# A change to a kernel

A Trainium2 kernel in raw Bass. Each change is traced through the code before it is run; then its result is given, and at the end why.

## The inputs

From the reference program:

~~~python
D_MODEL = 1024
BATCH = 1
SEQ = 2048
DEPTH = 1
D_MIX = D_MODEL
D_A = D_MIX // 4
D_B = D_MIX // 4
D_C = D_MIX // 2
A_HEADS = 4
A_HEAD_DIM = D_A // A_HEADS
SGU_CHUNK = 128
CONV_WIDTH = 31
C_HEADS = 4
C_HEAD_DIM = D_C // C_HEADS
HGRN_CHUNK = 64
LN_EPS = 1e-5
DEEPNORM_ALPHA = (2 * DEPTH) ** 0.25
DEEPNORM_BETA = (8 * DEPTH) ** -0.25
SPLIT_SIZES = (D_A, D_A, D_A, D_B, D_B, D_B, D_C, D_C, D_C, D_C)
D_IN = 3 * D_A + 3 * D_B + 4 * D_C
_first_inputs = first_inputs
_narrow_inputs = first_inputs
D_MIX_2 = D_MODEL
POOL_WINDOWS = (2, 4, 8, 16)
N_POOL_GROUPS = len(POOL_WINDOWS)
POOL_WIDTH = D_MIX_2 // 4
POOL_GROUP = POOL_WIDTH // N_POOL_GROUPS
DIFF_WIDTH = D_MIX_2 // 2
DIFF_HEAD_DIM = 64
DIFF_HEADS = DIFF_WIDTH // (2 * DIFF_HEAD_DIM)
SB_WIDTH = D_MIX_2 - POOL_WIDTH - DIFF_WIDTH
SB_HEAD_DIM = 64
SB_HEADS = SB_WIDTH // SB_HEAD_DIM
D_IN_2 = POOL_WIDTH + 3 * DIFF_WIDTH + 3 * SB_WIDTH
D_FF = -(-(8 * D_MODEL) // (3 * 256)) * 256
Q_BLOCK = 128
def setup_inputs(seed=0):
    out = dict(first_inputs(seed))
    for name, value in second_inputs(seed + 1).items():
        if name != "x":
            out[name + "_2"] = value
    return out
def setup_inputs(seed=0):
    import zlib
    import numpy as np
    out = dict(_drawn_inputs(seed))
    spreads = {}
    factors = {'lam_q2_2': 64.0, 'lam_k2_2': 64.0}
    for name, (base, spread) in spreads.items():
        noise = np.random.default_rng([zlib.crc32(name.encode()), seed]).standard_normal(out[name].shape)
        drawn = base * np.exp(spread * noise) if base else spread * noise
        out[name] = __import__('jax').numpy.asarray(drawn.astype(out[name].dtype))
    for name, factor in factors.items():
        out[name] = (out[name] * factor).astype(out[name].dtype)
    return out
~~~

## The kernel

This version passes the check below. Parts that the changes do not touch are left out, as marked.

~~~python
import itertools
from contextlib import ExitStack
import concourse.bass as bass
from concourse import mybir
import numpy as np
ACT = mybir.ActivationFunctionType
ALU = mybir.AluOpType
AX = mybir.AxisListType
F32 = mybir.dt.float32
F32R = mybir.dt.float32r
BF16 = mybir.dt.bfloat16
I32 = mybir.dt.int32
S, D, T, F = 2048, 1024, 1024, 2816
ALPHA = 2.0 ** 0.25
BIG = 1e30
PAR = {}
_n = 0
for _name, _w in (("conv_w", 62), ("conv_b", 2), ("conv_g", 2), ("conv_bb", 2), ("hg_g", 4), ("hg_lb", 4),
                  ("sgu_g", 2), ("pool_s", 2), ("diff_g", 1), ("sb_g", 1), ("invcnt", 32), ("hmask", 192),
                  ("ident", 128), ("pool_w", 256)):
    PAR[_name] = (_n, _n + _w)
    _n += _w
NPAR = _n
# ... lines 24 to 32 left out
UNITS = ["s0", "s1", "d0", "d1", "d2", "d3"]
LEVELS = (0, 1, 2, 4, 8, 16)
XPOS = [2, 3, 6, 7, 0, 1, 4, 5]
SHARED = {name: sem for sem, names in (
# ... lines 37 to 57 left out
class Tally:
    def __init__(self, make):
        self.make, self.sem, self.value, self.n, self.met, self.counted = make, {}, {}, {}, {}, False
    def up(self, name, *key, by=1):
        sem = SHARED.get(name, name)
        if sem not in self.sem:
            self.sem[sem] = self.make(sem)
        self.n[sem] = self.n.get(sem, 0) + by
        if self.counted:
            assert self.value[name, key] == self.n[sem], (name, key)
        else:
            assert (name, key) not in self.value, (name, key)
            self.value[name, key] = self.n[sem]
        return self.sem[sem], by
    def at(self, name, *key):
        if not self.counted:
            return None, 1
        return self.sem[SHARED.get(name, name)], self.value[name, key]
    def new(self, engine, marks):
        best = {}
        for name, *key in marks if self.counted else ():
            sem = engine, SHARED.get(name, name)
            value = self.value[name, tuple(key)]
            if value > max(best.get(sem, (0,))[0], self.met.get(sem, 0)):
                best[sem] = value, (name, *key)
        self.met.update((sem, value) for sem, (value, _) in best.items())
        return [mark for _, mark in best.values()]
class Counting:
    def then_inc(self, sem, by):
        return self
    def wait_ge(self, sem, value):
        return self
    def _work(self, *a, **k):
        return self
# ... lines 92 to 95 left out
    def __init__(self, ap=None, name=None, free=()):
        self.ap, self.name, self.free = ap, name, free
def take(place):
    while place.free is None:
        yield False
    free, place.free = place.free, None
    return list(free)
def take_all(*places):
    frees = []
    for place in places:
        frees.append((yield from take(place)))
    return frees
def grab(place):
    assert place.free is not None
    free, place.free = place.free, None
    return list(free)
def weave(*threads):
    live = [[g, n] for g, n in threads]
    idle = 0
    while live:
        moved = False
        for it in list(live):
            for _ in range(it[1]):
                try:
# ... lines 120 to 128 left out
def build(nc, xt, xr, w1, wo1, w2, wo2, wgu, wd, rep, par, sgu_t, lam, masks, rows, out):
    ctx = ExitStack()
    sb = lambda name, shape, off, dt=F32: nc.alloc_sbuf_tensor_at(name, [128] + shape, dt, offset=off)
    tally = Tally(lambda name: ctx.enter_context(nc.semaphore("s_" + name)))
    up, at, new = tally.up, tally.at, tally.new
    C0 = 1152
    off = C0
    R0 = C0 + 10752
    def const(name, shape, dt=F32):
        nonlocal off
        made = sb(name, shape, off, dt)
        off += -(-int(np.prod(shape)) * (2 if dt == BF16 else 4) // 32) * 32
        return made
    PT = const("par", [NPAR])
    pc = lambda name, i=0, n=None: PT[:, PAR[name][0] + i:(PAR[name][0] + i + n if n else PAR[name][1])]
    WT = const("sgu_wt", [4, 128])
    BIAS2 = const("bias2", [2, 128])
    IDB = const("identb", [128], BF16)
    MC = const("mask_c", [128], BF16)
    MS = const("mask_s", [128], BF16)
    STATE = const("state", [4, 128])
    CH = const("conv_hist", [2, 30])
    PH = const("pool_hist", [2, 15])
    LB = const("lb", [4])
    OML = const("oml", [4])
    DG = const("dg", [1])
    MHALF = const("mhalf", [1])
    NLAM = const("nlam", [1])
    ST1 = const("st1", [8, 6])
    ST2 = const("st2", [8, 2])
    RS = const("rs", [16])
    SS = const("ss", [16])
    NB = const("nb", [12, 2, 2])
    NBM = const("nbm", [12, 2])
    LS = const("ls", [12, 2])
    RLS = const("rls", [12, 4])
    US = const("us", [2, 16])
    UR = const("ur", [2, 16])
    assert off <= R0, off
    IDF = pc("ident")
    RING = 3
    RH = sb("ring_hi", [RING, 1024], R0, F32R)
    RL = sb("ring_lo", [RING, 1024], R0 + 12288, F32R)
    RAW = sb("ring_raw", [3, 1024], R0 + 24576)
    A0 = R0 + 36864
    B0 = A0 + 65536
    W0 = B0 + 65536
    AH = sb("a_hi", [8, 1024], A0, F32R)
    AL = sb("a_lo", [8, 1024], A0 + 32768, F32R)
    BH = sb("b_hi", [8, 1024], B0, F32R)
    BL = sb("b_lo", [8, 1024], B0 + 32768, F32R)
    IB = [sb(f"ib{i}", [8, 256], W0 + 8192 * i) for i in range(2)]
    FB = [sb(f"fb{i}", [1024], W0 + 16384 + 12288 * i) for i in range(2)]
    QB = [sb(f"qb{i}", [1024], W0 + 20480 + 12288 * i) for i in range(2)]
    GB = [sb(f"gb{i}", [1024], W0 + 24576 + 12288 * i) for i in range(2)]
    KB = sb("kb", [1024], W0 + 40960)
    STL = sb("stl", [8, 32], W0 + 45056)
    GT = sb("gt", [512], W0 + 46080)
    SCT = sb("sct", [8, 128], B0)
    KT = sb("kt", [8, 128], B0 + 4096)
    TB = sb("tb", [1024], B0 + 32768)
    SBUF = sb("sstate", [8, 128], B0 + 32768 + 4096)
    HC = [sb(f"hc{i}", [1054], B0 + 20480 + 4224 * i) for i in range(2)]
    CT = sb("ct", [8, 256], B0 + 32768 + 20480)
    CS = sb("cs", [512], B0 + 32768 + 28672)
    CY = sb("cy", [512], B0 + 32768 + 30720)
    ACC = [sb(f"acc{i}", [1024], B0 + 8192 + 4096 * i) for i in range(2)]
    BG = [sb(f"bg{i}", [1024], B0 + 32768 + 8192 + 4096 * i) for i in range(2)]
    XR = sb("xres", [8, 1024], W0)
    HT1 = [sb(f"htmp{i}", [1024], o) for i, o in enumerate((W0 + 32768, A0, A0 + 32768))]
    REP = [sb(f"rep{i}", [1024], W0 + 36864 + 4096 * i) for i in range(3)]
    SH = [sb(f"sh{i}", [1024], A0 + 8192 + 8192 * i, F32R) for i in range(3)]
    SL = [sb(f"sl{i}", [1024], A0 + 12288 + 8192 * i, F32R) for i in range(3)]
    SLP = [sb(f"sl_p{i}", [1024], A0 + 12288 + 8192 * i) for i in range(3)]
    VST = sb("vst", [2, 8, 128], A0 + 40960)
    PX = [sb(f"px{i}", [1039], A0 + 49152 + 4160 * i) for i in range(3)]
    UB = (W0, B0)
    UK = [sb(f"uk{i}", [2, 2048], UB[i], F32R) for i in range(2)]
    UV = [sb(f"uv{i}", [16, 128], UB[i] + 16384) for i in range(2)]
    UQ = [sb(f"uq{i}", [2, 2, 512], (W0 + 24576, R0)[i], F32R) for i in range(2)]
    ROWS_B = ([sb(f"rowa{i}", [2048], B0 + 24576 + 8192 * i) for i in range(4)],
              [sb(f"rowb{i}", [2048], (B0 + 57344, W0 + 32768, W0 + 40960)[i]) for i in range(3)])
    ROWS_A = ([sb(f"rowc{i}", [1024], B0 + 24576 + 4096 * i) for i in range(6)],
              [sb(f"rowd{i}", [1024], W0 + 32768 + 4096 * i) for i in range(4)])
    UVS = sb("uv_shifted", [16, 128], W0 + 40960)
    ORAW = [sb(f"oraw{i}", [8, 128], R0 + 8192 + 4096 * i) for i in range(2)]
    ATS = [sb(f"ats{i}", [512], R0 + 8192 + 2048 * i) for i in range(8)]
    wo_at = [[W0, W0 + 8192, B0 + 49152, W0 + 24576, W0 + 16384, B0 + 40960, B0 + 24576, B0 + 32768],
             [W0, W0 + 8192, W0 + 24576, W0 + 16384] + [B0 + 24576 + 8192 * i for i in range(4)]]
    WO = [[(sb(f"wo_h{hf}{k}", [1024], o, F32R), sb(f"wo_l{hf}{k}", [1024], o + 4096, F32R))
# ... lines 219 to 222 left out
    AFH = sb("af_hi", [2, 1024], B0 + 24576, F32R)
    AFL = sb("af_lo", [2, 1024], B0 + 32768, F32R)
    WD = [(sb(f"wd_hi{i}", [1024], B0 + 40960 + 8192 * i, F32R), sb(f"wd_lo{i}", [1024], B0 + 45056 + 8192 * i, F32R))
          for i in range(2)]
    TF = [(sb(f"tf_hi{i}", [4, 512], W0 + 16384 * i, F32R), sb(f"tf_lo{i}", [4, 512], W0 + 16384 * i + 8192, F32R))
          for i in range(3)]
    TF.append((sb("tf_hi3", [4, 512], A0 + 49152, F32R), sb("tf_lo3", [4, 512], A0 + 57344, F32R)))
    JUNK = sb("junk", [1024], W0 + 40960)
    FG = sb("fg", [1024], W0 + 45056)
    RHF, RLF = ([sb(f"{n}{i}", [1024], R0 + o + 4096 * i) for i in range(RING)] for n, o in (("rhf", 0), ("rlf", 12288)))
    AHP, ALP = sb("a_hi_p", [8, 1024], A0), sb("a_lo_p", [8, 1024], A0 + 32768)
    AFHP, AFLP = sb("af_hi_p", [2, 1024], B0 + 24576), sb("af_lo_p", [2, 1024], B0 + 32768)
    TFP = [(sb(f"tf_hi_p{i}", [4, 512], W0 + 16384 * i), sb(f"tf_lo_p{i}", [4, 512], W0 + 16384 * i + 8192))
           for i in range(3)]
    TFP.append((sb("tf_hi_p3", [4, 512], A0 + 49152), sb("tf_lo_p3", [4, 512], A0 + 57344)))
    XRAW = [[sb(f"xraw{hf}{i}", [1024], (B0 + 32768, W0)[hf] + 4096 * i) for i in range(8)] for hf in range(2)]
    TMPC = sb("tmpc", [256], W0)
    LAMT = sb("lamt", [4, 64], W0 + 1024)
    ROWT = sb("rowt", [768], W0 + 2048)
    ONES = sb("ones", [128], W0 + 8192)
    RW = sb("rw", [512], W0 + 9216)
    LJ = sb("lj", [64], W0 + 12288)
    SM = sb("sm", [32], W0 + 13312)
    PSALL = ctx.enter_context(nc.psum_tensor("ps", [128, 4096], F32))
    PS = [PSALL[:, 512 * i:512 * i + 512] for i in range(8)]
    x1s = nc.dram_tensor("x1_scr", [16, 128, 1024], F32, kind="Internal").ap()
    ksc = nc.dram_tensor("k_scr", [6, 2, 128, 2048], F32, kind="Internal").ap()
    qsc = nc.dram_tensor("q_scr", [6, 2, 128, 1024], F32, kind="Internal").ap()
    vsc = nc.dram_tensor("v_scr", [6, 128, 16, 128], F32, kind="Internal").ap()
    f32 = lambda ap: ap.bitcast(F32)
    lo_, hi_ = slice(0, 512), slice(512, 1024)
    FORMS = [{"b11": (BH[:, 0:4, lo_], BL[:, 0:4, lo_]), "b21": (BH[:, 4:8, lo_], BL[:, 4:8, lo_]),
# ... lines 255 to 259 left out
    PLAIN = [{"t1": TFP[3], "t2": TFP[0], "t3": TFP[1], "t4": TFP[2]},
             {"t1": (AHP[:, 0:4, hi_], ALP[:, 0:4, hi_]), "t2": TFP[0], "t3": TFP[1], "t4": TFP[2]}]
    PLAN = []
    emit = lambda *step: PLAN.append(step)
    BK = [Place() for _ in range(8)]
    jobs, where = [], {}
    def job(name, src, dst=None, gate=None, eng=("pool", "pool"), raw=None, wide=False, pair=0):
        where[name] = len(jobs)
        jobs.append(dict(name=name, src=src, dst=dst, gate=gate, eng=eng, raw=raw, wide=wide, pair=pair, done=None, forms=[]))
# ... lines 269 to 272 left out
        s.free = None
# ... lines 274 to 295 left out
    def lower():
        while half:
            n = half.pop(0)
            j = jobs[n]
            emit("lower", n)
            j["done"] = ("lo_" + j["eng"][1], n)
            j["raw"].free = [j["done"]]
# ... lines 303 to 357 left out
    def narrow():
        if not wide["back"]:
            z, f = wide["z"], wide["forms"]
            wide["back"] = [(z[2], [wide["u"], wide["v"], wide["raw"]]), (z[0], f[0:2]), (z[1], f[2:4])]
            ptr["ring"] = z[2]
        while wide["back"] and all(s.free is not None for s in wide["back"][0][1]):
            i, part = wide["back"].pop(0)
            ring[i].free = [m for s in part for m in s.free]
        if not wide["back"]:
            wide["forms"] = None
# ... lines 368 to 388 left out
    def getform(name, k, ahead=4):
        n = where[name]
        while len(jobs[n]["forms"]) <= k:
            if not split_next():
                yield False
        for _ in range(ahead):
            if not split_next():
                break
    def get(name, ahead=2):
        n = where[name]
        while ptr["split"] <= n:
            if not split_next():
                yield False
        while ptr["split"] < min(len(jobs), n + ahead + 1):
            if not split_next():
                break
        if jobs[n]["done"] is None:
            lower()
        return jobs[n]
    for hf in range(2):
        nb = 0
        for i, name in enumerate(ORDER1):
            for p in range(2 if name in ("i0", "i1", "av0") else 1):
                job(f"w1{hf}{name}{p}", w1[nb])
                nb += 1
            if i < 2:
                for kp in range(4 if hf == 0 else 8 * i):
                    c, kp = (i, kp) if hf == 0 else divmod(kp, 4)
                    job(f"x{hf}{c}{kp}", xt[hf, c, kp],
                        (AH[:, 2 * kp:2 * kp + 2, 512 * c:512 * c + 512], AL[:, 2 * kp:2 * kp + 2, 512 * c:512 * c + 512]),
                        f"x{hf}", ("act", "dve") + ("later",) * hf, xraw[hf][4 * c + kp])
        for k, row in enumerate(ROWS1):
            job(f"wo1{hf}{k}", wo1[row], (AH[:, k, :], AL[:, k, :]) if k else None, f"wo1{hf}",
                ("act", "dve") if k else ("pool", "pool"))
        nb = 0
        for name in ORDER2:
            for p in range(2 if name[1] == "v" else 1):
                m = [i + 1 for q in PAIRS2 for i in range(2) if q[i] == name]
                job(f"w2{hf}{name}{p}", w2[nb], eng=("act", "dve") if name + str(p) == "dv10" else ("pool", "pool"),
                    pair=m[0] if m else 0, wide=bool(m))
                nb += 1
        for k, row in enumerate(ROWS2):
            job(f"wo2{hf}{k}", wo2[row], tuple(x[:, :] for x in WO[hf][k]), f"wo2{hf}{k}", ("act", "dve"))
        for g in range(11):
            for x in range(2):
                for m in range(2):
                    a, b = (x, m) if g == 0 else (m, x)
                    job(f"gu{hf}{g}{x}{m}", wgu[4 * g + 2 * a + b], pair=m + 1 if g else 0, wide=True)
            for m in range(2):
                job(f"wd{hf}{g}{m}", wd[2 * g + m], (WD[m][0][:, :], WD[m][1][:, :]), f"wd{hf}{g}",
                    ("act", ("pool", "dve")[m], "later") + ("held",) * bool(g), wide=True)
    gates["x0"] = []
    def late(pre):
        for _ in range(12):
            yield True
        emit("late", 0)
        for _ in range(4):
# ... lines 446 to 454 left out
    def plan_first(hf, pre, ydone, begin):
# ... lines 456 to 458 left out
        FREE = begin["b"]
        fbuf, qbuf, gbuf = ([Place(free=begin["w"]), Place(free=begin["w1"])] for _ in range(3))
        fbuf[1].free = begin["w"]
        ibuf = [Place(free=begin["ib"]), Place(free=begin["ib"])]
        gts = Place(free=begin["gt"])
        def feature(*names):
            for c in range(2):
# ... lines 466 to 510 left out
        def dense1():
            for name in ORDER1:
                if name in ("i0", "i1", "av0"):
                    yield from pair(name, ibuf[1 if name == "i1" else 0])
                elif name in ("ag0", "glu0"):
                    yield from feature(name, {"ag0": "ag1", "glu0": "val0"}[name])
                elif name not in ("val0", "ag1"):
                    yield from feature(name)
            gates[f"wo1{hf}"] = [("dense", hf, "ag1", 1)]
            ydone.add("dense")
# ... lines 521 to 648 left out
        def load():
            while state["load"] < len(loads):
                t, when = loads[state["load"]]
                if not can(when) or when == "start" and "joint" not in state:
                    return
                emit("residual", hf, which, t)
                state["load"] += 1
# ... lines 656 to 734 left out
    def plan_forms(hf, x, can1, can2, marks):
        while not can1():
            yield False
        for z in range(2):
            for i in range(7):
                emit("xform", hf, x, z, i)
                if i == 6:
                    marks.add(("t", z))
                yield True
        while not can2():
            yield False
        for z in range(2):
            for i in range(3):
                emit("xform1", hf, x, z, i)
                if i == 2:
                    marks.add(("t1", z))
                if x:
                    yield True
            if x:
                yield True
    def plan_seven(hf, x, name, key, marks, claim, settled, between=None):
        n = where[name]
        P = lambda p: ("wino", hf, *key, p)
        def prod(p, k, b, free):
            wide["step"] += 1
            yield from getform(name, k)
            f = jobs[n]["forms"][k]
            emit("wino", hf, x, key, p, b, free, f, n, k)
            f["slot"].free = [P(p)]
        b0, b1, b2 = ((wide["turn"] + i) % 3 for i in range(3))
        wide["turn"] += 1
        free = yield from take(BK[b0])
# ... lines 767 to 777 left out
        free = yield from take(BK[b1])
        yield from prod("t4", 1, b1, free)
        yield True
        free = yield from take(BK[b2])
# ... lines 782 to 785 left out
        free = yield from take(BK[3])
# ... lines 787 to 791 left out
        free = yield from take(BK[b2])
# ... lines 793 to 800 left out
        free = yield from take(BK[b0])
# ... lines 802 to 806 left out
        free = yield from take(BK[3])
# ... lines 808 to 810 left out
    def plan_second(hf, env):
# ... lines 812 to 818 left out
        def spilled(name, si):
            stage[si].free = [(f"spill_s{si}", hf, name, 1 if name[1] == "q" else 3)]
            env["sp"][name[1], UNITS.index(name[0] + name[2])] = stage[si].free
        def rows_ready(ts):
            while any(t not in env["hT", 1] for t in ts):
                yield False
# ... lines 825 to 873 left out
        def queries_keys(names):
            at_ = {}
            def claim(m):
                si = next(n_stage) % 3
                held = yield from take(stage[si])
                at_[m] = si
                emit("claim", hf, names, m, si, held)
            def settled():
                if names == PAIRS2[-1]:
                    env["free"] = [("wino_c", hf, names, 1, 0)]
            yield from plan_seven(hf, 0, f"w2{hf}{names[1]}0", (names,), env["marks", 0], claim, settled)
            for m, name in enumerate(names):
                emit("spill_qk", hf, name, at_[m], [("wino_lo", hf, names, m, 0), ("wino_lo", hf, names, m, 1)])
                spilled(name, at_[m])
            yield True
        def dense2():
            while ("last", 1) not in env:
                yield False
            for s in stage + [vst, px]:
                s.free = [("proj", hf, 1, 7, 1)]
            yield from feature(ORDER2[0:3])
            yield from pair("sv0", 1)
            yield from feature(["u1"])
            yield from pair("dv0", 6)
            while ("turned", 1) not in env:
                yield False
            for names in PAIRS2:
                yield from queries_keys(names)
            yield from pair("dv1", 1)
            while "pool" not in env:
                yield False
            env["dense2"] = [("dense", hf, "2dv1", 3), ("pool_lo", hf, 1, 1)]
            env["spilled"] = [m for s in stage + [vst] for m in s.free]
        def pool():
            for j in range(2):
                while not until(f"u{j}", 2):
                    yield False
                emit("pool_sum", hf, j)
                for _ in range(3):
                    yield True
                while ("turned", 1) not in env:
                    yield False
                for c in range(2):
                    free = yield from take(BK[6 + c])
                    emit("pool_mix", hf, j, c, free)
                    BK[6 + c].free = [("pool_lo", hf, j, c)]
                    env["mix"][j, c] = ("pool_lo", hf, j, c)
                yield True
                px.free = [("pool_mm", hf, j, 1), ("pool_hist", hf, j), ("pooled", hf, j)]
            env["pool"] = True
        forms = plan_forms(hf, 0, lambda: ("turned", 1) in env, lambda: "pool" in env, env["marks", 0])
        return [(dense2(), 1), (pool(), 1), (forms, 2)]
    def plan_attention(hf, env):
        kbuf, vbuf, uqs = ([Place(), Place()] for _ in range(3))
        for s in kbuf + vbuf + uqs:
            s.free = None
        loaded = set()
        def kv_loader(what, buf):
            while "free" not in env:
                yield False
            buf[0].free = list(env["free"])
            for u in range(6):
                while any((w, u) not in env["sp"] for w in ("qk" if what == "k" else "v")):
# ... lines 937 to 940 left out
                    emit("load_before", hf, u, [("shifted", hf, u - 1)] if u else env["free"])
                loaded.add((what, u))
                yield True
        def q_loader():
            while "free" not in env:
                yield False
            uqs[0].free = list(env["free"])
            for u in range(6):
                for c in range(2):
                    while any((w, u) not in env["sp"] for w in "qk"):
                        yield False
                    free = yield from take(uqs[c])
                    emit("load_q", hf, u, c, free + env["sp"]["q", u])
                    loaded.add(("q", u, c))
                    yield True
        rows_a, rows_b = ROWS_A if hf == 0 else ROWS_B
        NA, NR = len(rows_a), len(rows_b)
        LV = NA - 1
# ... lines 959 to 971 left out
        def scores(st, r, b):
            n = st["n"]
            width = min(8, n - 8 * b) * 128
            nb = -(-width // 512)
            j = -(-cnt["s"] // nb) * nb % 4
            cnt["s"] = j + nb
            free = list(dict.fromkeys(m for z in range(nb) for m in grab(BK[j + z])))
            emit("scores", hf, st, r, b, j, width, free, row_free[0][st["x"] % NA],
                 row_free[1][st["x"] % NR] if st["kind"] == "d" else [],
                 stat.get(st["x"] - 12, []) if b == 0 else [])
            for z in range(nb):
                BK[j + z].free = [("sig_b", hf, st["x"], b) if st["kind"] == "s" else ("smin", hf, st["x"], r, b)]
            t = [("scores", hf, st["x"], r, b)]
            if b == -(-n // 8) - 1 and st["i"] % 4 == 3 and (r == 0 if st["kind"] == "d" else r == 1):
                uqs[st["i"] // 4].free = t
                if st["i"] == 7:
                    kbuf[st["u"] % 2].free = t
                if st["u"] == 5 and st["i"] == 3:
                    gates[f"wo2{hf}{2 if hf else 3}"] = t
                if st["u"] == 4 and st["i"] == 7:
                    for k in range(2 if hf else 3):
                        gates[f"wo2{hf}{k}"] = t
        def score_units(st):
            nblk = -(-st["n"] // 8)
            if st["kind"] == "s":
                return [lambda b=b: scores(st, st["hh"], b) for b in range(nblk)]
            return [lambda r=r, b=b: scores(st, r, b) for r in (1, 0) for b in range(nblk)]
        def combine(st):
            emit("combine", hf, st)
            row_free[1][st["x"] % NR] = [("attn", hf, st["x"])]
        def stick(st):
            emit("stick", hf, st)
        def tbank():
            cnt["b"] += 1
            return 4 + cnt["b"] % 2
        def slot(st):
            n = 8 if st["kind"] == "s" else 6 if st["u"] == 2 else 4
            for _ in range(n):
                si = 8 - n + cnt["t"] % n
                cnt["t"] += 1
                if used.get(("ats", si), 0) is not None:
                    return si
            assert False, "no place for transposed tiles"
# ... lines 1015 to 1072 left out
        def value_units(st):
            def unit(g):
                transposed(st, g)
                if st["kind"] == "s" and st["hh"] == 0 and waiting:
                    valued()
                while len(waiting) > 2:
                    valued()
            return [lambda g=g: unit(g) for g in range(-(-st["n"] // 4))]
        def norm_heads(st, g, b):
            cs = slice(512 * g, 512 * g + 512)
            o, a = AHP[:, st["mt"], cs], ALP[:, st["mt"], cs]
            emit("heads", hf, st, g, b, a)
            BK[b].free = [("heads", hf, st["u"], g)]
            def back():
                tb = tbank()
                emit("back", hf, st, g, tb, grab(BK[tb]), o, a)
                BK[tb].free = [("back_o", hf, st["u"], g)]
                norm(st, g, o, a)
            tail.append((now[0], back))
        def norm(st, g, o, a):
            u, x = st["u"], st["u"] % 2
            emit("o_norm", hf, st, g, o, a, used.get(("us", x, g), []))
            used["us", x, g] = [("o_normed", hf, u, g)]
            def flip():
                b = tbank()
                emit("flip", hf, st, g, o, b, grab(BK[b]))
                BK[b].free = [("mix_lo", hf, u, g)]
                settle.append((now[0] + 1, (st["mt"], g), ("mix_lo", hf, u, g)))
                used["oraw", x, g] = [("flip", hf, u, g)]
            tail.append((now[0] + (3 if st["kind"] == "d" else 6), flip))
        def attend():
# ... lines 1104 to 1108 left out
            emit("attend", hf, fd + env["dense2"])
            kbuf[1].free = vbuf[1].free = [("dense", hf, "2dv1", 3)]
            uqs[1].free = fd
            N = len(steps)
            for x in range(N + LV):
                now[0] = x
                st = steps[x] if x < N else None
                mid = steps[x - 1] if 0 < x <= N else None
                old = steps[x - LV] if x >= LV else None
                if st:
                    while ("k", st["u"]) not in loaded or ("q", st["u"], st["i"] // 4) not in loaded:
                        yield False
                if x == 3:
                    emit("attend", hf, env["spilled"])
                for u in range(2):
                    if st and x == 6 * u:
                        while ("v", u) not in loaded:
                            yield False
                        emit("differences", hf, u)
# ... lines 1128 to 1147 left out
                if x == N - 1:
                    grab(kbuf[1])
                    env["qk"] = True
                if x > N - 9 and ptr["split"] < where[f"gu{hf}000"]:
# ... lines 1152 to 1175 left out
        afree.free = None
# ... lines 1177 to 1197 left out
        def winograd(g, x, between):
            def claim(m):
                if m == x == 0:
                    emit("claim", hf, (g, x), m, None, (yield from take(afree)))
            yield from plan_seven(hf, 1, f"gu{hf}{g}{x}1", (g, x), marks, claim, lambda: None, between)
            yield True
# ... lines 1204 to 1246 left out
        def ready():
            if ("turned", 2) in env:
                if afree.free is None and "begun" not in env:
                    env["begun"] = True
                    afree.free = []
                return True
            return False
# ... lines 1254 to 1263 left out
    for _ in range(11):
        split_next()
    emit("load_small")
    for hf in range(2):
        ydone = set()
        env = {("hT", 1): set(), ("hT", 2): set(), ("marks", 0): set(), ("marks", 1): set(), "sp": {}, "mix": {},
               ("start", 1): [("sgu_lo", hf, 1, 1)], ("start", 2): [("valued", hf, 63, 2 * hf + 1), ("attn", hf, 63)]}
# ... lines 1271 to 1274 left out
            def __contains__(self, key):
                return key in ydone
# ... lines 1277 to 1285 left out
    def tensor(pe):
        def products(o, pairs, begin=True, end=True):
            for i, (ah, al, bh, bl) in enumerate(pairs):
                pe.matmul(o, ah, bh, start=begin and i == 0, stop=False)
                pe.matmul(o, ah, bl, start=False, stop=False)
                last = pe.matmul(o, al, bh, start=False, stop=end and i == len(pairs) - 1)
            return last
        def turn(o, i):
            return pe.transpose(o, i, IDF[0:i.shape[0], 0:i.shape[0]])
        for kind, *a in PLAN:
# ... lines 1296 to 1308 left out
            elif kind == "dense":
# ... lines 1310 to 1312 left out
                XH, XL = (BH, BL) if name[0] == "2" else (AH, AL)
# ... lines 1314 to 1329 left out
            elif kind == "dense2":
                hf, name, tp, s, b, free, b0, b1 = a
                XH, XL = (BH, BL) if name[0] == "2" else (AH, AL)
# ... lines 1333 to 1465 left out
            elif kind == "joint":
                hf, which, k, free, blk, ready = a
                row = (ROWS1 if which == 1 else ROWS2)[k]
                OH, OL = (BH, BL) if which == 1 else (AH, AL)
# ... lines 1470 to 1482 left out
            elif kind == "tile":
                hf, which, t, n, free, ready = a
                rows_ = ROWS1 if which == 1 else ROWS2
                OH, OL = (BH, BL) if which == 1 else (AH, AL)
# ... lines 1487 to 1523 left out
            elif kind == "pool_mix":
# ... lines 1525 to 1528 left out
                for i in range(2):
                    z = slice(64 * i, 64 * i + 64)
                    t = pe.matmul(PS[6 + c][z, :], pc("pool_w")[z, 128 * j + 64 * i:128 * j + 64 * i + 64],
                                  PX[1 + i][z, o[i] + 512 * c:o[i] + 512 * c + 512], start=True, stop=True)
                t.then_inc(*up("pool_mm", hf, j, c))
            elif kind == "scores":
                hf, st, r, b, j, width, free, _, _, _ = a
                n, u, i, K, Q = st["n"], st["u"], st["i"], UK[st["u"] % 2], UQ[st["i"] // 4]
                for mark in new("pe", free):
                    pe.wait_ge(*at(*mark))
                if b == 0 and i % 4 == 0 and r == (1 if st["kind"] == "d" else st["hh"]):
                    if i == 0:
                        for mark in new("pe", [(f"ld_k{u % 2}", hf, u)]):
                            pe.wait_ge(*at(*mark))
                    for z in range(4):
                        for mark in new("pe", [(f"ld_q{i // 4}{z}", hf, u)]):
                            pe.wait_ge(*at(*mark))
                qs = slice(128 * (i % 4), 128 * (i % 4) + 128)
                for c in range(0, width, 512):
                    ww = min(512, width - c)
                    o = PSALL[:, 512 * j + c:512 * j + c + ww]
                    ks = slice(1024 * b + c, 1024 * b + c + ww)
# ... lines 1551 to 1618 left out
    def shaped(j):
        return j["from"].rearrange("p (a b) -> p a b", a=j["hl"][0].shape[1]) if len(j["hl"][0].shape) == 3 else j["from"]
    def quarter(n, k):
        a, b = jobs[n - 1]["from"], jobs[n]["from"]
        return (a[:, lo_], b[:, hi_], a[:, hi_], a[:, lo_], b[:, lo_], b[:, hi_], a[:, hi_])[k]
    def env_free(hf):
        return [("wino_c", hf, PAIRS2[-1], 1, 0)]
    def env_start(hf, which):
        return [("sgu_lo", hf, 1, 1)] if which == 1 else [("valued", hf, 63, 2 * hf + 1), ("attn", hf, 63)]
    def scalar(act):
        copy = lambda o, i, **k: act.activation(o, i, ACT.Copy, **k)
        stage = {}
        for kind, *a in PLAN:
            if kind == "load_small":
                act.dma_start(PT[:, :], par).then_inc(*up("ld_par", by=16))
                act.dma_start(WT[:, :, :], sgu_t.rearrange("p (h t) -> p h t", h=4)).then_inc(*up("ld_sgu", by=16))
                act.dma_start(TMPC[:, :], masks).then_inc(*up("ld_msk", by=16))
                act.dma_start(LAMT[:, :, :], lam.rearrange("p (h t) -> p h t", h=4)).then_inc(*up("ld_lam", by=16))
                act.dma_start(ROWT[0:1, :], rows).then_inc(*up("ld_row", by=16))
            elif kind == "late" and a[0] == 0:
                for mark in new("act", [("late_dve", "s0")]):
# ... lines 1640 to 1765 left out
            elif kind == "conv_fin":
# ... lines 1767 to 1769 left out
                if i + c:
                    for mark in new("act", [("conv_cy", hf, i if c else 0, 1 - c)]):
                        act.wait_ge(*at(*mark))
                act.activation(CS[:, :], PS[3][:, :], ACT.Silu, scale=pc("conv_g", i, 1), bias=pc("conv_bb", i, 1)).then_inc(
                    *up("conv_silu", hf, i, c))
            elif kind == "residual":
# ... lines 1776 to 1783 left out
                else:
# ... lines 1785 to 1790 left out
                    act.dma_start(XR[:, XPOS[t], :] if which == 1 else XR2[t][:, :],
                                  xr[hf * T + 128 * t:hf * T + 128 * t + 128, :] if which == 1 else x1s[8 * hf + t]
                                  ).then_inc(*up(f"ld_res{t}", hf, which, by=16))
            elif kind == "norm_a":
                hf, which, t, held, _ = a
# ... lines 1796 to 1804 left out
            elif kind == "norm_b":
                hf, which, t = a
                if which == 1:
                    for mark in new("act", [("norm_out", hf, t)]):
                        act.wait_ge(*at(*mark))
                    act.dma_start(x1s[8 * hf + t], HT1[t % 3][:, :]).then_inc(*up(f"spill{t}", hf, by=16))
            elif kind == "turn":
                hf, which, t, _ = a
# ... lines 1813 to 1873 left out
                    act.wait_ge(*at(*mark))
                if tp == 0:
                    for mark in new("act", held):
                        act.wait_ge(*at(*mark))
                copy(VST[:, :, 2 * tp:2 * tp + 2, :].rearrange("p u t d -> p t u d"),
                     PS[b][:, :].rearrange("p (t u d) -> p t u d", t=2, u=2)).then_inc(*up("evac", hf, "2" + name, tp))
            elif kind == "pool_mix":
                hf, j, c, _ = a
                for mark in new("act", [("pool_mm", hf, j, c)]):
                    act.wait_ge(*at(*mark))
                if j + c == 0:
                    for mark in new("act", [("spill7", hf)]):
                        act.wait_ge(*at(*mark))
                act.activation(AH[:, j, 512 * c:512 * c + 512], PS[6 + c][:, :], ACT.Copy, scale=pc("pool_s", j, 1)).then_inc(
                    *up("pool_hi", hf, j, c))
            elif kind == "attend":
# ... lines 1890 to 1892 left out
            elif kind == "scores" and a[1]["kind"] == "s":
                hf, st, r, b, j, width, _, free_a, _, _ = a
                src, sl = PSALL[:, 512 * j:512 * j + width], slice(1024 * b, 1024 * b + width)
                for mark in new("act", free_a + [("scores", hf, st["x"], r, b)]):
                    act.wait_ge(*at(*mark))
                act.activation(st["ra"][:, sl], src, ACT.Sigmoid, scale=-0.125).then_inc(*up("sig_b", hf, st["x"], b))
            elif kind == "exp":
                hf, st, r = a
# ... lines 1901 to 1944 left out
            elif kind == "flip":
# ... lines 1946 to 1948 left out
                act.activation(AH[:, st["mt"], 512 * g:512 * g + 512], PS[b][:, :], ACT.Copy,
                               scale=DG[:, 0:1] if st["kind"] == "d" else pc("sb_g")).then_inc(*up("mix_hi", hf, st["u"], g))
            elif kind == "evac_gu":
                hf, m, c, x, b = a
# ... lines 1953 to 1977 left out
    def vector(dve):
# ... lines 1979 to 2017 left out
        def made(x, key, m, c):
            z = slice(512 * c, 512 * c + 512)
            if x == 0:
                return SLP[stage[m]][:, z]
            return (AFHP if key[1] else AFLP)[:, m, z]
        def finish(hf, x, key, m, c):
            z = slice(512 * c, 512 * c + 512)
            if x and key[1]:
                for mark in new("dve", [("wino_c", hf, *key, m, c), ("silu_g", hf, key[0], m, c)]):
                    dve.wait_ge(*at(*mark))
                tt(AFLP[:, m, z], AFLP[:, m, z], AFHP[:, m, z], ALU.mult).then_inc(*up("gu_mul", hf, key[0], m, c))
        def lower(hf, x, key, m, c):
            z = slice(512 * c, 512 * c + 512)
            if x == 0:
                si = stage[m]
                for mark in new("dve", [("wino_hi", hf, *key, m, c)]):
                    dve.wait_ge(*at(*mark))
                tt(SL[si][:, z], SLP[si][:, z], f32(SH[si][:, z]), ALU.subtract).then_inc(*up("wino_lo", hf, *key, m, c))
            elif key[1]:
                for mark in new("dve", [("af_hi", hf, key[0], m, c)]):
                    dve.wait_ge(*at(*mark))
                tt(AFL[:, m, z], AFLP[:, m, z], f32(AFH[:, m, z]), ALU.subtract).then_inc(*up("af_lo", hf, key[0], m, c))
        for kind, *a in PLAN:
            if kind == "late" and a[0] == 0:
# ... lines 2042 to 2046 left out
                times(DG[:, :], pc("diff_g"), 0.8)
                tt(SM[:, 0:4], pc("hg_lb"), pc("hg_lb"), ALU.subtract).then_inc(*up("late_dve", "s0"))
                stt(LJ[:, :], LAMT[:, 0, :], 1.0, LAMT[:, 1, :], ALU.mult, ALU.mult, accum_out=SM[:, 24:25]).then_inc(
                    *up("late_dve", "la"))
# ... lines 2051 to 2153 left out
            elif kind == "hg_fin":
# ... lines 2155 to 2157 left out
                for g in range(2):
                    cs = slice(512 * g, 512 * g + 512)
                    for mark in new("dve", [("hg_back", hf, h, g)]):
                        dve.wait_ge(*at(*mark))
                    stt(TB[:, cs], PS[(7, 4)[g]][:, :], pc("hg_g", h, 1), GB[h % 2][:, cs], ALU.mult, ALU.mult).then_inc(
                        *up("hg_y", hf, h, g))
                for g in range(2):
# ... lines 2165 to 2199 left out
            elif kind == "sgu_mix":
# ... lines 2201 to 2210 left out
                stt(KB[:, cs].rearrange("p (n t) -> p n t", n=4), PS[6 + j][:, :].rearrange("p (n t) -> p n t", n=4),
                    pc("sgu_g", j, 1), BIAS2[:, j, :].unsqueeze(1).to_broadcast([128, 4, 128]), ALU.mult, ALU.add).then_inc(
                    *up("sgu_m", hf, g, j))
                for mark in new("dve", [("gate", hf, f"ag{j}", g), ("sgu_m", hf, g, j)]):
# ... lines 2215 to 2261 left out
            elif kind == "turn":
                hf, which, t, _ = a
                tc = slice(128 * t, 128 * t + 128)
                OH, OL = (BH, BL) if which == 1 else (AH, AL)
# ... lines 2266 to 2438 left out
            elif kind == "pool_mix":
# ... lines 2440 to 2443 left out
                if j + c == 0:
                    for mark in new("dve", [("spill5", hf)]):
                        dve.wait_ge(*at(*mark))
                stt(AL[:, j, cs], PS[6 + c][:, :], pc("pool_s", j, 1), f32(AH[:, j, cs]), ALU.mult, ALU.subtract).then_inc(
                    *up("pool_lo", hf, j, c))
            elif kind == "attend":
# ... lines 2450 to 2535 left out
        def rsqrt(o, i, mul, eps, name, *key):
            pool.tensor_scalar(o, i, mul, eps, op0=ALU.mult, op1=ALU.add).then_inc(*up(name + "_var", *key))
            for mark in new("pool", [(name + "_var", *key)]):
                pool.wait_ge(*at(*mark))
            tt(o, o, MHALF[:, 0:1].to_broadcast([128, i.shape[1]]), ALU.pow).then_inc(*up(name + "_rs", *key))
# ... lines 2541 to 2764 left out
    def sync(sp):
        for kind, *a in PLAN:
            if kind == "load":
                n, = a
                j = jobs[n]
                for mark in new("sp", j["raw_free"]):
                    sp.wait_ge(*at(*mark))
                sp.dma_start(j["from"], j["src"]).then_inc(*up(j["landed"], n, by=16))
            elif kind == "spill_qk":
                hf, name, si, held = a
# ... lines 2775 to 2777 left out
                for x, s in enumerate((SH[si], SL[si])):
                    if name[1] == "q":
                        sp.dma_start(qsc[u, x], f32(s[:, :])).then_inc(*up(f"spill_s{si}", hf, name, x, by=16))
                    else:
                        for r in range(2):
                            sp.dma_start(ksc[u, r, 64 * x:64 * x + 64, hf * T:hf * T + T], f32(s[64 * r:64 * r + 64, :])
                                         ).then_inc(*up(f"spill_s{si}", hf, name, 2 * x + r, by=16))
            elif kind == "spill_v":
                hf, name, u0 = a
                for mark in new("sp", [("evac", hf, "2" + name, 3)]):
                    sp.wait_ge(*at(*mark))
                for u in range(2):
                    sp.dma_start(vsc[u0 + u, :, 8 * hf:8 * hf + 8, :], VST[:, u, :, :]).then_inc(
                        *up(f"spill_v{u}", hf, name, by=16))
            elif kind in ("load_k", "load_v"):
                hf, u, held = a
# ... lines 2794 to 2796 left out
                if kind == "load_k":
                    sp.dma_start(f32(UK[u % 2][:, :, 0:128 * nt]), ksc[u, :, :, 0:128 * nt].rearrange("r p c -> p r c")
                                 ).then_inc(*up(f"ld_k{u % 2}", hf, u, by=16))
                else:
                    sp.dma_start(UV[u % 2][:, 0:nt, :], vsc[u, :, 0:nt, :]).then_inc(*up(f"ld_v{u % 2}", hf, u, by=16))
            elif kind == "load_before":
                hf, u, held = a
# ... lines 2804 to 2806 left out
                for i, (p0, p1) in enumerate(((1, 113), (113, 128))):
                    sp.dma_start(UVS[p0:p1, 0:nt, :], vsc[u, p0 - 1:p1 - 1, 0:nt, :]).then_inc(*up(f"ld_before{i}", hf, u, by=16))
                sp.dma_start(UVS[0:1, 1:nt, :], vsc[u, 127:128, 0:nt - 1, :]).then_inc(*up("ld_before2", hf, u, by=16))
            elif kind == "load_q":
                hf, u, c, held = a
                for mark in new("sp", held):
                    sp.wait_ge(*at(*mark))
                for r in range(2):
                    for z in range(2):
                        sp.dma_start(f32(UQ[c][64 * z:64 * z + 64, r, :, :]), qsc[
                            u, :, 64 * r:64 * r + 64, 512 * c:512 * c + 512].rearrange("h p c -> p h c")).then_inc(
                            *up(f"ld_q{c}{2 * r + z}", hf, u, by=16))
            elif kind == "load_fg":
                hf, = a
                for mark in new("sp", [("wino", hf, 10, 1, "b22")]):
                    sp.wait_ge(*at(*mark))
                sp.dma_start(FG[:, :], rep[4]).then_inc(*up("ld_fg", hf, by=16))
            elif kind == "out":
                hf, t = a
# ... lines 2826 to 2831 left out
                sp.dma_start(out[hf * T + 128 * t:hf * T + 128 * t + 128, :], XR2[t][:, :]).then_inc(
                    *up(f"st_out{t}", hf, by=16))
        for t in range(8):
            for mark in new("sp", [(f"st_out{t}", 1)]):
# ... lines 2836 to 2845 left out
def tiles(w, order, col, pairs):
    out = []
    for name in order:
        c = 128 * (col[name[:-1]] + int(name[-1]) * (2 if name in pairs else 1))
        if name in pairs:
            b = w[:, c:c + 256].reshape(2, 4, 128, 256).transpose(0, 2, 1, 3).reshape(2, 128, 1024)
            out += [b[0], b[1]]
        else:
            out.append(w[:, c:c + 128].reshape(8, 128, 128).transpose(1, 0, 2).reshape(128, 1024))
    return np.ascontiguousarray(np.stack(out))
def layout(i):
# ... lines 2857 to 2863 left out
    a["w2"] = tiles(f(i["w_in_2"])[0], ORDER2, COL2, ("sv0", "dv0", "dv1"))
# ... lines 2865 to 2873 left out
    def put(name, v):
        p[:, PAR[name][0]:PAR[name][1]] = v
# ... lines 2876 to 2893 left out
    put("hmask", np.tile(np.stack(hm, 1).reshape(32, 192), (4, 1)))
# ... lines 2895 to 2907 left out
NAMES = ["xt", "xr", "w1", "wo1", "w2", "wo2", "wgu", "wd", "rep", "par", "sgu_t", "lam", "masks", "rows"]
def kernel(**inputs):
    import concourse.bacc as bacc
    from concourse.bass_utils import run_bass_kernel_spmd
    nc = bacc.Bacc("TRN2", target_bir_lowering=False, num_devices=1, dynamic_dma_scratch_size=1024)
    arrays = layout(inputs)
    args = [nc.dram_tensor(n, arrays[n].shape, mybir.dt.from_np(arrays[n].dtype), kind="ExternalInput").ap()
            for n in NAMES]
    out = nc.dram_tensor("y", (S, D), F32, kind="ExternalOutput").ap()
    build(nc, *args, out)
    r = run_bass_kernel_spmd(nc, [arrays], core_ids=[0])
    return r.results[0]["y"].reshape(1, S, D)
~~~

## The check

Each version is built for the chip and then run in the instruction-level simulator with its race detector on. The run must end, and the outputs must be finite and agree with the reference within bounds. A version can fail by a data race, a semaphore race, a deadlock, NaN or inf, wrong values, a read of memory that it has not written, or a refusal by the build. The simulator fills memory that was never written with NaN and refuses most reads of bytes that still belong to an earlier tile. The race detector takes semaphore waits and drains, with what follows from them, as order. Queue order serves between TensorE's matmuls and transposes, except in the row-tile case below; on another engine it does not order a compute instruction's write after an earlier compute instruction's read, whatever the distance. It also counts as data races, when nothing orders them, two engines on one PSUM bank and 32-partition quadrant, reads included; two matmuls from different row tiles of one tiling mode into one bank and quadrant; and two Pool instructions in which different Q7 cores both read or both write the same 16 partitions, the cores being counted from each operand's start partition. A wait on an engine's compute instruction covers its earlier compute instructions. Most reads of SBUF or PSUM bytes last written under another tensor's name are refused, padding included.

## Change 1, to the kernel above

~~~diff
--- before.py
+++ after.py
@@ -154,6 +154,7 @@
     DG = const("dg", [1])
     MHALF = const("mhalf", [1])
     NLAM = const("nlam", [1])
+    WARM = const("warm", [1])
     ST1 = const("st1", [8, 6])
     ST2 = const("st2", [8, 2])
     RS = const("rs", [16])
@@ -205,7 +206,8 @@
     UB = (W0, B0)
     UK = [sb(f"uk{i}", [2, 2048], UB[i], F32R) for i in range(2)]
     UV = [sb(f"uv{i}", [16, 128], UB[i] + 16384) for i in range(2)]
-    UQ = [sb(f"uq{i}", [2, 2, 512], (W0 + 24576, R0)[i], F32R) for i in range(2)]
+    UQ = [sb(f"uq{i}", [2, 2, 512], (W0 + 24576, R0, W0 + 32768)[i], F32R) for i in range(3)]
+    uq_of = lambda u, c: 2 if u == 0 and c == 1 else c
     ROWS_B = ([sb(f"rowa{i}", [2048], B0 + 24576 + 8192 * i) for i in range(4)],
               [sb(f"rowb{i}", [2048], (B0 + 57344, W0 + 32768, W0 + 40960)[i]) for i in range(3)])
     ROWS_A = ([sb(f"rowc{i}", [1024], B0 + 24576 + 4096 * i) for i in range(6)],
@@ -424,7 +426,7 @@
         for name in ORDER2:
             for p in range(2 if name[1] == "v" else 1):
                 m = [i + 1 for q in PAIRS2 for i in range(2) if q[i] == name]
-                job(f"w2{hf}{name}{p}", w2[nb], eng=("act", "dve") if name + str(p) == "dv10" else ("pool", "pool"),
+                job(f"w2{hf}{name}{p}", w2[nb], eng=("act", "dve") if name + str(p) == "dv11" else ("pool", "pool"),
                     pair=m[0] if m else 0, wide=bool(m))
                 nb += 1
         for k, row in enumerate(ROWS2):
@@ -924,7 +926,7 @@
         forms = plan_forms(hf, 0, lambda: ("turned", 1) in env, lambda: "pool" in env, env["marks", 0])
         return [(dense2(), 1), (pool(), 1), (forms, 2)]
     def plan_attention(hf, env):
-        kbuf, vbuf, uqs = ([Place(), Place()] for _ in range(3))
+        kbuf, vbuf, uqs = ([Place() for _ in range(n)] for n in (2, 2, 3))
         for s in kbuf + vbuf + uqs:
             s.free = None
         loaded = set()
@@ -944,12 +946,12 @@
         def q_loader():
             while "free" not in env:
                 yield False
-            uqs[0].free = list(env["free"])
+            uqs[0].free = uqs[2].free = list(env["free"])
             for u in range(6):
                 for c in range(2):
                     while any((w, u) not in env["sp"] for w in "qk"):
                         yield False
-                    free = yield from take(uqs[c])
+                    free = yield from take(uqs[uq_of(u, c)])
                     emit("load_q", hf, u, c, free + env["sp"]["q", u])
                     loaded.add(("q", u, c))
                     yield True
@@ -983,7 +985,7 @@
                 BK[j + z].free = [("sig_b", hf, st["x"], b) if st["kind"] == "s" else ("smin", hf, st["x"], r, b)]
             t = [("scores", hf, st["x"], r, b)]
             if b == -(-n // 8) - 1 and st["i"] % 4 == 3 and (r == 0 if st["kind"] == "d" else r == 1):
-                uqs[st["i"] // 4].free = t
+                uqs[uq_of(st["u"], st["i"] // 4)].free = t
                 if st["i"] == 7:
                     kbuf[st["u"] % 2].free = t
                 if st["u"] == 5 and st["i"] == 3:
@@ -1118,7 +1120,7 @@
                 if st:
                     while ("k", st["u"]) not in loaded or ("q", st["u"], st["i"] // 4) not in loaded:
                         yield False
-                if x == 3:
+                if x == 8:
                     emit("attend", hf, env["spilled"])
                 for u in range(2):
                     if st and x == 6 * u:
@@ -1533,7 +1535,7 @@
                 t.then_inc(*up("pool_mm", hf, j, c))
             elif kind == "scores":
                 hf, st, r, b, j, width, free, _, _, _ = a
-                n, u, i, K, Q = st["n"], st["u"], st["i"], UK[st["u"] % 2], UQ[st["i"] // 4]
+                n, u, i, K, Q = st["n"], st["u"], st["i"], UK[st["u"] % 2], UQ[uq_of(st["u"], st["i"] // 4)]
                 for mark in new("pe", free):
                     pe.wait_ge(*at(*mark))
                 if b == 0 and i % 4 == 0 and r == (1 if st["kind"] == "d" else st["hh"]):
@@ -1541,7 +1543,7 @@
                         for mark in new("pe", [(f"ld_k{u % 2}", hf, u)]):
                             pe.wait_ge(*at(*mark))
                     for z in range(4):
-                        for mark in new("pe", [(f"ld_q{i // 4}{z}", hf, u)]):
+                        for mark in new("pe", [(f"ld_q{uq_of(u, i // 4)}{z}", hf, u)]):
                             pe.wait_ge(*at(*mark))
                 qs = slice(128 * (i % 4), 128 * (i % 4) + 128)
                 for c in range(0, width, 512):
@@ -1877,6 +1879,8 @@
                         act.wait_ge(*at(*mark))
                 copy(VST[:, :, 2 * tp:2 * tp + 2, :].rearrange("p u t d -> p t u d"),
                      PS[b][:, :].rearrange("p (t u d) -> p t u d", t=2, u=2)).then_inc(*up("evac", hf, "2" + name, tp))
+                if name == "dv1" and tp == 2:
+                    act.activation(WARM[:, :], pc("pool_s", 0, 1), ACT.Sigmoid).then_inc(*up("warm", hf))
             elif kind == "pool_mix":
                 hf, j, c, _ = a
                 for mark in new("act", [("pool_mm", hf, j, c)]):
@@ -2813,9 +2817,9 @@
                     sp.wait_ge(*at(*mark))
                 for r in range(2):
                     for z in range(2):
-                        sp.dma_start(f32(UQ[c][64 * z:64 * z + 64, r, :, :]), qsc[
+                        sp.dma_start(f32(UQ[uq_of(u, c)][64 * z:64 * z + 64, r, :, :]), qsc[
                             u, :, 64 * r:64 * r + 64, 512 * c:512 * c + 512].rearrange("h p c -> p h c")).then_inc(
-                            *up(f"ld_q{c}{2 * r + z}", hf, u, by=16))
+                            *up(f"ld_q{uq_of(u, c)}{2 * r + z}", hf, u, by=16))
             elif kind == "load_fg":
                 hf, = a
                 for mark in new("sp", [("wino", hf, 10, 1, "b22")]):
~~~

### Trace

1. The diff, hunk by hunk.
 - `WARM = const("warm", [1])`: one more 32-byte entry in the constant area; everything after `NLAM` shifts by 32 bytes.
 - `UQ` gets a third buffer at W0+32768, [2, 2, 512] fp32 = 8192 bytes, so W0+32768..40960. `uq_of` sends (u=0, c=1) to it.
 - The (act, dve) split moves from job `dv10` to job `dv11`.
 - `uqs` becomes three Places.
 - `q_loader` frees 0 and 2 together and takes `uqs[uq_of(u, c)]`.
 - `scores` in the plan frees `uqs[uq_of(...)]`.
 - `attend` with `env["spilled"]` moves from x == 3 to x == 8.
 - PE operand `Q` and the `ld_q` waits follow `uq_of`.
 - ACT gets a Sigmoid into `WARM`, semaphore `warm`.
 - SP destination and semaphore names follow `uq_of`; four new names `ld_q20..ld_q23`.

2. Constant area, summed in bytes because of `assert off <= R0`. NPAR = 62+2+2+2+4+4+2+2+1+1+32+192+128+256 = 690, which is 2760 and pads to 2784. WT 2048 (4832), BIAS2 1024 (5856), IDB, MC, MS 768 (6624), STATE 2048 (8672), CH 256 (8928), PH 128 (9056), LB, OML, DG, MHALF, NLAM 160 (9216), ST1 192 (9408), ST2, RS, SS 192 (9600), NB 192 (9792), NBM 96, LS 96 (9984), RLS 192 (10176), US and UR 256 (10432). With WARM this is 10464, against 10752. It fits.

3. What lies at W0+32768..40960 before the new load? `TF[2]` hi is exactly that range, its lo is W0+40960..49152. `HT1[0]` and `REP[0]` lie there too, but they belong to the first projection, and `dense2` starts the pairs of `PAIRS2` only after `("turned", 1)`. The load's held marks are `env["free"]` = `("wino_c", hf, PAIRS2[-1], 1, 0)` plus the q spill. `PLAIN[0]` gives `"t4": TFP[2]`; the matching `FORMS` lines are left out. In `plan_seven` the t4 product is k = 1, the second of seven, and the combination that gives this mark waits on the t3 product, PE work issued later. The Trainium skill's TensorE page says matmuls start and complete in program order, so that mark covers the t4 reads. `load_before` for u = 0 overwrites the lo half under the same mark. The writers of TF[2] precede the PE reads they fed, so the chain closes for them too.

4. Who writes that range after the load? For hf 0, `rowd0` and `rowd1`; for hf 1, `rowb1`. Could an s step write them while UQ[2] is live? `scores` passes `row_free[1]` only `if st["kind"] == "d"`, and the printed s branch on ACT writes `st["ra"]`. `UVS` shares W0+40960 with `rowb2` and with `rowd2`, `rowd3` during the first s unit, which fits second rows unused by s. The body of `stick` is not printed. Units 0 and 1 are s with two heads and eight blocks, 16 steps each, so the first d step is x = 32. UQ[2] is read last in u = 0, at x ≤ 15. A d row is derived from scores of x ≥ 32, and waiting on that PE instruction covers the earlier PE reads.

5. Place bookkeeping by hand. Start: all None. When `free` appears, 0 and 2 are set. (0,0) takes 0; (0,1) takes 2, no longer waiting for `attend`. (1,0) waits on 0 until u=0, i=3, r=1. (1,1) takes 1, set by `uqs[1].free = fd`. After u=0, i=7, Place 2 is freed and nobody takes it. Middle: u=3, c=1 takes 1, freed by u=2, i=7. Last: u=5, c=1 takes 1, freed by u=4, i=7. Could Place 1 be overwritten with a wrong free list? For u=0 the release goes to Place 2, so `fd` stays until (1,1) takes it. The `take` copies the list, so the shared list object does no harm. No endless wait in the planner.

6. Semaphores of the q loads. SP increments `ld_q{uq_of(u,c)}{2r+z}` with key (hf, u); PE waits on `ld_q{uq_of(u, i // 4)}{z}` with z = 0..3, key (hf, u). At u=0, i=4 it is `ld_q20..23`; at u=1, i=4, `ld_q10..13`. Each has its own increments: 16 in hf 0, 32 in hf 1. The hf 1 DMA waits for a wino_c of hf 1, far behind PE's wait in hf 0, so the increments of two halves cannot mix. Values are recomputed by the tally. The `SHARED` table is left out, so the semaphore total cannot be formed; five more are requested.

7. Names and reads: UQ[2] is written through `f32(UQ[...])` and read as `Q`, one tensor. Four DMAs write partitions 64z..64z+63 for each r, so all 128 partitions and both r are filled. PE waits on all four.

8. The moved `attend`. `env["spilled"]` holds the spill marks of the three stages (A0+8192..32768, which is AH rows 2..7) and of `VST` (A0+40960..49152, AL rows 2 and 3). Which instruction first writes those between x = 3 and x = 8? Printed attention writes to A are `norm_heads` and what follows it: `AHP[:, st["mt"], cs]`, `ALP`, then `flip`. Mark `("heads", hf, u, g)` has no head index, so it comes once both heads of a group of four blocks are valued. With either nesting of hh and i, that group's last score step is x ≥ 7. Values trail by LV = NA − 1, 5 for hf 0 and 3 for hf 1, so x ≥ 10, after the emission at x = 8. ATS and ORAW start at R0+8192, rows are in B and W. `pool_mix` writes AH and AL rows 0 and 1 with its own waits. `transposed` and `valued` are not printed, but no printed write to A falls in the gap. Later waits are rederived by `new`, so a dropped one would be reinstated where its mark is named.

9. `differences` at x = 0 and x = 6: does it need the spilled wait? `UVS` and `UV` are in W0 and B0, and the DRAM reads carry held marks through the loader. This does not depend on A.

10. Job swap. `name + str(p) == "dv11"` matches name dv1, p = 1, which exists since `name[1] == "v"` gives two jobs. `done` is `("lo_" + eng[1], n)`, computed from the entry, and ring slots are freed by marks. `split_next` is left out. Both engine pairs are already in use on these buffers and neither writes PSUM. The load and conversion depend on earlier plan steps, so no cycle shows.

11. WARM. ACT reads `pc("pool_s", 0, 1)`, [128, 1] fp32, loaded by `ld_par`. ACT has waited on `late_dve` s0, a DVE read of PT behind that DMA. Sigmoid without a bias is already used in `scores`. Output is a legal SBUF [128, 1]. The write of hf 1 follows that of hf 0 by many cross-engine waits on later ACT results. Nobody reads WARM or waits on `warm`. The preceding VST copy and the table switch do not interact.

12. Weighing. No fault is found on printed lines. The riskiest access is the DMA into UQ[2] over TF[2] hi, closed by `uqs[0].free = uqs[2].free = list(env["free"])`. Next are the later spilled wait, closed by LV ≥ 3 after x ≥ 7, and the uncounted semaphore total. A pass is forecast.

Verdict before the run: it passes the check (chance of passing: 82 in 100).

### Result

The version passed the check. It also gave the right result on a Trainium2 chip.

## Why change 1 passed

A near version failed with a semaphore race:

~~~text
SemaphoreRace: SP (I-33257) increments semaphore 191:s_ld_q10 from 16 to 32 and is not ordered after PE (I-5002)'s wait for it >= 16, which can be met by SP (I-33223) (incremented it to 16) and also by this update: on hardware the wait may pass after either.
~~~

From that version to this one:

~~~diff
--- before.py
+++ after.py
@@ -1544,5 +1544,5 @@
                             pe.wait_ge(*at(*mark))
                     for z in range(4):
-                        for mark in new("pe", [(f"ld_q{i // 4}{z}", hf, u)]):
+                        for mark in new("pe", [(f"ld_q{uq_of(u, i // 4)}{z}", hf, u)]):
                             pe.wait_ge(*at(*mark))
                 qs = slice(128 * (i % 4), 128 * (i % 4) + 128)
@@ -2820,5 +2820,5 @@
                         sp.dma_start(f32(UQ[uq_of(u, c)][64 * z:64 * z + 64, r, :, :]), qsc[
                             u, :, 64 * r:64 * r + 64, 512 * c:512 * c + 512].rearrange("h p c -> p h c")).then_inc(
-                            *up(f"ld_q{c}{2 * r + z}", hf, u, by=16))
+                            *up(f"ld_q{uq_of(u, c)}{2 * r + z}", hf, u, by=16))
             elif kind == "load_fg":
                 hf, = a
~~~

The easiest break is in the `ld_q` semaphores. The near version placed (u=0, c=1) in `UQ[2]` but counted it on `ld_q{c}`, so `ld_q10` went to 16 for u=0 and to 32 for u=1.

The u=1 load takes Place 1, whose `uqs[1].free = fd` names no score of u=0. The release after u=0, i=7 goes to Place 2. Nothing made SP's second increment wait until PE had passed its wait for 16, or until the first increment had come, and the message reports the race on `s_ld_q10`. Before the change, one buffer held both loads, and `uqs[st["i"] // 4].free = t` put PE's scores between them.

Here both lines use `ld_q{uq_of(u, c)}...`, so the count follows the buffer. `ld_q20` gets one load per half. `ld_q10` starts at u=1, and each later load in a half takes Place 1, freed by the previous unit's i=7 scores, which follow PE's wait. Across halves, the first load into Place 2 is held by `env["free"]` of hf 1.

The rule behind the message: an increment that could also meet an earlier wait, which does not count it, must be ordered after that wait or after the increments that the wait counts. The version also gave the right result on the chip.

The trace in hindsight. Step 6 came nearest: it saw that the names follow `uq_of`, but closed only the crossing between halves. It never tested two consecutive loads within a half, where the near version failed; step 5's Place trips held the missing order.

Step 6 is false in "Each has its own increments: 16 in hf 0, 32 in hf 1": that fits `ld_q20..23`. `ld_q10..13` take u=1 to u=5, so they reach 80 in hf 0 and 96 at u=1 of hf 1.

Steps 3, 4, 8 and 10 leaned on left-out lines (`FORMS`, `stick`, `transposed`, `valued`, `split_next`). The pass settles for this version the doubts on the semaphore total, the load over `TF[2]` and the later spilled wait.

To carry over. When a load is moved to an extra buffer, check that its semaphore follows the buffer: if two loads into different buffers share one, find what orders the second increment after the consumer's wait for the first, or after the first increment itself, since buffer reuse no longer does.
